# Stacked sequence layers: forgetting attention, retention, long convolution, gated linear attention

A Trainium2 kernel in raw Bass, and a series of changes to it. Each change is traced through the code, then its result is given.

The kernel keeps 512 tokens by 1024 features resident in `X` and passes them through several sequence layers. Weight blocks stream by DMA through the five `raw` slots and are split into a high half by the scalar engine and a low half by the vector or Pool engine, into the three slots of `wh` and `wl`, before the PE multiplies the halves. Blocks marked `ada` in the same stream are instead accumulated on the vector engine into `ada_acc`, then transposed and reduced into `mod` and `modc`. Each engine records its operations in a list; every marked operation returns a ticket of semaphore and count, and the `after` lists become the waits when the lists are replayed. Many buffers are placed by hand over the same bytes, so those tickets must also order the reuse of memory.

## The inputs

The reference program's inputs, by name, type and shape:

~~~text
x: float32 [1, 512, 1024]
mem: float32 [1, 256, 1024]
norm_g: float32 [2, 1024]
fox_w_in: float32 [1, 1024, 7180]
fox_b_f: float32 [1, 12]
ret_w_in: float32 [1, 1024, 5632]
mem_norm_g: float32 [1024]
w_mem_kv: float32 [2, 1024, 1024]
w_out: float32 [2, 2048, 1024]
final_norm_g: float32 [1024]
c_2: float32 [1, 1024]
ctx_2: float32 [1, 256, 1024]
c_ctx_2: float32 [1024]
w_ada_2: float32 [1, 1024, 6144]
b_ada_2: float32 [1, 6144]
norm_mix_2: float32 [1, 1024]
norm_mlp_2: float32 [1, 1024]
w_in_2: float32 [1, 1024, 3104]
conv_w_2: float32 [1, 3, 1536]
conv_b_2: float32 [1, 1536]
filt_w1_2: float32 [1, 33, 64]
filt_b1_2: float32 [1, 64]
filt_w2_2: float32 [1, 64, 64]
filt_b2_2: float32 [1, 64]
filt_w3_2: float32 [1, 64, 64]
filt_b3_2: float32 [1, 64]
filt_freq_2: float32 [1, 64]
filt_wout_2: float32 [1, 64, 1024]
hyena_bias_2: float32 [1, 512]
gk_w_fwd_2: float32 [1, 16, 256]
gk_b_fwd_2: float32 [1, 256]
gk_w_bwd_2: float32 [1, 16, 256]
gk_b_bwd_2: float32 [1, 256]
gla_norm_2: float32 [1, 128]
w_out_2: float32 [1, 1024, 1024]
w_mlp1_2: float32 [1, 1024, 4096]
w_mlp2_2: float32 [1, 4096, 1024]
norm_final_2: float32 [1024]
~~~

## The kernel

This version passes the check below. Parts that the changes do not touch are left out, as marked.

~~~python
import math
from contextlib import ExitStack
import numpy as np
import concourse.bass as bass
from concourse import mybir
ALU = mybir.AluOpType
ACT = mybir.ActivationFunctionType
AX = mybir.AxisListType
F32 = mybir.dt.float32
F32R = mybir.dt.float32r
BF16 = mybir.dt.bfloat16
U32 = mybir.dt.uint32
KB = 1024
BASE = 16640
NRAW, NW = 5, 3
T = 512
MAGIC = 12582912.0
TWO_PI_HI = 6.28125
TWO_PI_LO = 2.0 * math.pi - 6.28125
PI_BELOW = 3.1415925
PAR = {}
_at = 0
# ... lines 23 to 27 left out
NPAR = _at
class Count:
    def __init__(self, sem):
        self.sem, self.n = sem, 0
class Line:
    def __init__(self, count):
        self.count, self.work, self.seen = count, [], {}
# ... lines 35 to 42 left out
    def do(self, f, *a, after=(), **k):
        self.wait(*after)
        self.count.n += 1
        self.work.append((f, a, k, self.count.sem, 1))
        return (self.count, self.count.n)
    def dma(self, f, dst, src, count, after=()):
        self.wait(*after)
        count.n += 16
        self.work.append((f, (dst, src), {}, count.sem, 16))
        return (count, count.n)
# ... lines 53 to 65 left out
    def __init__(self, ap):
        self.ap, self.free = ap, ()
def weight_plan():
    plan = []
    def pair(w, k0, k1, cols):
        for k in range(k0, k1, 4):
            plan.append(("w", w, k, cols))
    def ada(i):
        plan.append(("ada", i // 8, i % 8, None))
    left = [8 * g + k for g in (2, 3, 4, 5, 0, 1) for k in range(8)][::-1]
    def kv(l, j):
        pair("kv%d" % l, 0, 8, (256 * j,))
    plan.append(("f", "fox", 0, None))
    pair("fox", 0, 8, (4620,))
    kv(0, 0)
    kv(0, 1)
    pair("fox", 0, 8, (5132 + 1536,))
    kv(0, 2)
    kv(0, 3)
    kv(1, 0)
    pair("fox", 0, 8, (4876,))
    kv(1, 1)
    kv(1, 2)
    pair("fox", 0, 8, (5132 + 1792,))
    kv(1, 3)
    for p in range(6):
        for cols in (1536 + 256 * p, 256 * p, 3072 + 256 * p, 5132 + 256 * p):
            pair("fox", 0, 8, (cols,))
            ada(left.pop())
    for n in range(4):
        for k in (12, 0, 4, 8):
            pair("out0", k, k + 4, (256 * n,))
            if k % 8 == 0:
                ada(left.pop())
    for cols in [3072, 3584 + 1536, 3328, 3584 + 1792]:
        pair("ret", 0, 8, (cols,))
    for p in range(6):
        for cols in ((128 * p, 768 + 128 * p), (1536 + 256 * p,), (3584 + 256 * p,)):
            pair("ret", 0, 8, cols)
            for _ in range(2):
                if left:
                    ada(left.pop())
    for n in range(4):
        for k in (12, 0, 4, 8):
            pair("out1", k, k + 4, (256 * n,))
    for cols in (512, 1024, 768, 1280, 0, 256, 2560, 1536):
        pair("in2", 0, 8, (cols,))
    plan.append(("g", "in2", 0, None))
    for cols in (1792, 2048, 2304, 2816):
        pair("in2", 0, 8, (cols,))
# ... lines 116 to 132 left out
def build(nc, a, out, stack):
    V, S, G, PE, SP = nc.vector, nc.scalar, nc.gpsimd, nc.tensor, nc.sync
    sems = []
    def count(name):
        c = Count(stack.enter_context(nc.semaphore(name)))
        sems.append(c)
        return c
    def at(name, shape, kb, dt=F32, extra=0):
        return nc.alloc_sbuf_tensor_at(name, shape, dt, offset=BASE + int(kb * KB) + extra)
# ... lines 142 to 149 left out
    psum = stack.enter_context(nc.psum_tensor("banks", [128, 8, 512], F32))
# ... lines 151 to 153 left out
    X = at("X", [128, 8, T], 44)
    HH = at("HH", [128, 8, T], 60, F32R)
    HL = at("HL", [128, 8, T], 76, F32R)
    OH = at("OH", [128, 16, T], 92, F32R)
    OL = at("OL", [128, 16, T], 124, F32R)
# ... lines 159 to 173 left out
    def P(name, i=0, n=1):
        o = PAR[name][0] + i
        return par[:, o:o + n]
    def copy(dst, src, after=()):
        return act.do(S.activation, dst, src, ACT.Copy, after=after)
    def copy_scaled(dst, src, scale, after=()):
        return act.do(S.activation, dst, src, ACT.Copy, scale=scale, after=after)
    def afn(dst, src, f, after=(), **k):
        return act.do(S.activation, dst, src, f, after=after, **k)
    def tt(dst, x, y, op, after=()):
        return dve.do(V.tensor_tensor, dst, x, y, op, after=after)
    def ts(dst, x, s1, s2, op0, op1=None, after=()):
        if op1 is None:
            return dve.do(V.tensor_scalar, dst, x, s1, None, op0, after=after)
        return dve.do(V.tensor_scalar, dst, x, s1, s2, op0, op1, after=after)
    def stt(dst, x, s, y, op0, op1, after=()):
        return dve.do(V.scalar_tensor_tensor, out=dst, in0=x, scalar=s, in1=y, op0=op0, op1=op1, after=after)
    def vcopy(dst, src, after=()):
        return dve.do(V.tensor_copy, dst, src, after=after)
    def mm(dst, w, x, start, stop, after=(), mark=False):
        f = pe.do if mark else pe.quiet
        return f(PE.matmul, dst, w, x, start=start, stop=stop, skip_group_check=True, after=after)
    def tr(dst, x, after=(), mark=False):
        f = pe.do if mark else pe.quiet
        return f(PE.transpose, dst, x, ident[:, :], after=after)
    bank = [Bank(psum[:, i, :]) for i in range(8)]
    lot = [0]
    def halves(t, h_dst, l_dst, after, bias=None):
        return low_half(t, h_dst, l_dst, high_half(t, h_dst, after, bias), after, bias)
    def high_half(t, h_dst, after, bias=None):
        if bias is None:
            return copy(h_dst, t, after=after)
        return afn(h_dst, t, ACT.Identity, bias=bias, after=after)
    def low_half(t, h_dst, l_dst, m, after, bias=None):
        if bias is not None:
            return stt(l_dst, t, bias, h_dst.bitcast(F32), ALU.add, ALU.subtract, after=[m, *after])
        lot[0] += 1
        if lot[0] % 3:
            return pool.do(G.tensor_tensor, l_dst, t, h_dst.bitcast(F32), ALU.subtract, after=[m, *after])
        return tt(l_dst, t, h_dst.bitcast(F32), ALU.subtract, after=[m, *after])
# ... lines 214 to 216 left out
    landed, ready = {}, {}
    st = {"split": 0, "raw": 0, "take": 0, "nsplit": 0}
    later = []
    ada_acc = [at("ada%d" % i, [128, 1024], o) for i, o in enumerate((140, 201.5, 100, 104, 108, 112, 144))]
    ada_mark, ada_free = [None] * 7, [[] for _ in range(7)]
    silu_c = []
    def load_raw():
        i = st["raw"]
        if i >= len(plan):
            return
        st["raw"] += 1
        s = i % NRAW
        landed[i] = sp.dma(SP.dma_start, raw[:, s, :], a["wst"][i], s_raw[s], after=raw_free[s])
    def ada_reduce(which, dst, bias, h):
        def go():
            b = bank[6 + h if which in (0, 1, 6) else 6]
            for j in range(4):
                k = tr(b.ap[:, 128 * j:128 * j + 128], ada_acc[which][:, 512 * h + 128 * j:512 * h + 128 * j + 128],
                       after=[ada_mark[which], *b.free], mark=(j == 3))
            r = dve.do(V.tensor_reduce, dst[:, 4 * h:4 * h + 4],
                       b.ap.rearrange("p (j q) -> p j q", j=4), AX.X, ALU.add, after=[k])
            b.free = [r]
            ada_free[which] = [k]
            if h:
                ada_done.append(tt(dst, dst, bias, ALU.add, after=[r]))
        return go
    ada_done = []
    def ada(g, k, s, m):
        targets = [((2, 4, 0, 6, 1, 1)[g], small["sc"])] + ([((3, 5)[g], small["scc"])] if g < 2 else [])
        while k == 0 and g == 5 and later:
            later.pop(0)[1]()
        for w, c in targets:
            acc = ada_acc[w][:, :]
            if k == 0:
                m2 = ts(acc, raw[:, s, :], c[:, 0:1], None, ALU.mult, after=[m, *silu_c, *ada_free[w]])
            else:
                m2 = stt(acc, raw[:, s, :], c[:, k:k + 1], acc, ALU.mult, ALU.add, after=[m, ada_mark[w]])
            ada_mark[w] = m2
        raw_free[s] = [m2]
        if k == 7:
            for i, (w, _) in enumerate(targets):
                d = (mod, modc)[i][:, 8 * g:8 * g + 8]
                for h in range(2):
                    later.append((st["take"] + 4 + 2 * i + h, ada_reduce(w, d, P("bada", 8 * g, 8), h)))
    def split_next():
        i = st["split"]
        if i >= len(plan):
            return False
        st["split"] += 1
        s, m = i % NRAW, landed[i]
        kind = plan[i][0]
        if kind == "ada":
            ada(plan[i][1], plan[i][2], s, m)
            load_raw()
            return split_next()
        u = st["nsplit"]
        st["nsplit"] += 1
        q = u % NW
        m1 = copy(wh[:, q, :], raw[:, s, :], after=[m, *w_free[q]])
        if u < 25:
            m2 = tt(wl[:, q, :], raw[:, s, :], wh[:, q, :].bitcast(F32), ALU.subtract, after=[m1, *w_free[q]])
        else:
            m2 = pool.do(G.tensor_tensor, wl[:, q, :], raw[:, s, :], wh[:, q, :].bitcast(F32), ALU.subtract, after=[m1])
        raw_free[s] = [m2]
        ready[u] = m1, m2
        load_raw()
        return True
    def take():
        u = st["take"]
        st["take"] += 1
        while st["nsplit"] <= u + 2 and split_next():
            pass
        while later and later[0][0] <= u:
            later.pop(0)[1]()
        return u % NW, ready[u]
    def release(q, m):
        w_free[q] = [m]
    def features(xh, xl, kts, n, first, last, after, banks, slot=None, by_k=False):
        q, (mh, ml) = slot or take()
        w = [wh[:, q, :].rearrange("p (k n) -> p k n", k=4), wl[:, q, :].rearrange("p (k n) -> p k n", k=4)]
# ... lines 297 to 322 left out
        if slot is None:
            release(q, e)
    def tokens(xh, xl, nt_tok, kh, after, banks, slot=None):
        q, m = slot or take()
        w = [wh[:, q, :].rearrange("p (k n) -> p k n", k=4), wl[:, q, :].rearrange("p (k n) -> p k n", k=4)]
# ... lines 328 to 339 left out
        return q, m, e
    def unit_f(xh, xl, n=T, after=(), banks=None, by_k=False, beside=None):
        banks = banks or bank[0:2]
        for kh in range(2):
            features(xh, xl, range(4 * kh, 4 * kh + 4), n, kh == 0, kh == 1, after, banks, by_k=by_k)
            if kh == 0 and beside:
                beside()
    def unit_t(xh, xl, n=4, after=(), banks=None):
        banks = banks or bank[0:2]
        for kh in range(2):
            q, m, e = tokens(xh, xl, n, kh, after, banks)
            release(q, e)
# ... lines 352 to 365 left out
    R = at("R", [128, T], C0 + 38)
    ACC = at("ACC", [128, T], C0 + 24)
    ACC2 = at("ACC2", [128, T], C0 + 22)
    one = eps[:, 1:2]
    M = {}
    tfree = [[], []]
    turn = [0]
    def temp():
        turn[0] += 1
        i = turn[0] % 2
        return i, (T1, T2)[i], tfree[i]
    def add_square(t, n, first, after, acc=None, scale=1.0, name="acc"):
        acc = acc or ACC
        i, q, tf = temp()
        m = afn(q[:, 0:n], t, ACT.Square, after=[*after, *tf], scale=scale)
        if first:
            m = vcopy(acc[:, 0:n], q[:, 0:n], after=[m, *M.get(name + " free", [])])
        else:
            m = tt(acc[:, 0:n], acc[:, 0:n], q[:, 0:n], ALU.add, after=[m, M[name]])
        tfree[i] = [m]
        M[name] = m
# ... lines 387 to 389 left out
    def rstd(src, after, n, dim, dst, dst_free, b):
# ... lines 391 to 398 left out
        return e, afn(dst, dst, ACT.Exp, after=[m], scale=-0.5)
    def acc_rstd(n, free=(), b=bank[6]):
        e, m = rstd(ACC[:, 0:n], [M["acc"]], n, 1024, R[:, 0:n], [*M.get("R free", []), *free], b)
        M["acc free"] = [e]
        return m
    def normed(src, g, rm, n, xh, xl, after, bias=None, ks=range(8), before=None, scale=None):
        scale = scale or R
        ms, low = Tiles(), []
        def finish_low():
            i, *a = low.pop()
            if k < 2:
                lot[0] = 2
            ms.append(low_half(*a))
            tfree[i] = [ms[-1]]
        for k in ks:
            mb = [before(k)] if before else []
            i, t, tf = temp()
            m = stt(t[:, 0:n], src[:, k, 0:n], g(k), scale[:, 0:n], ALU.mult, ALU.mult, after=[rm, *tf, *after, *mb])
            b = None if bias is None else bias(k)
            mh = high_half(t[:, 0:n], xh[:, k, 0:n], [m, *after], b)
            ms.high.append(mh)
            if low:
                finish_low()
            low.append((i, t[:, 0:n], xh[:, k, 0:n], xl[:, k, 0:n], mh, [m, *after], b))
        if low:
            finish_low()
            M["R free"] = [m]
        return ms
    MX = at("MX", [128, 8, 256], 148)
    MH, ML = at("MH", [128, 8, 256], 124, F32R), at("ML", [128, 8, 256], 132, F32R)
    maskf = at("maskf", [128, 128], 183.5)
    RM = at("RM", [128, 1, 256], C0 + 8)
# ... lines 431 to 444 left out
    M["eps"] = dve.do(V.memset, one, 1.0)
    def scaled_halves(src, g, k, xh, xl, ms, m_in, free=()):
        m = copy_scaled(xh[:, k, :], src[:, k, :], P(g, k), [m_in, m_par, *free])
        ms.high.append(m)
        ms.append(stt(xl[:, k, :], src[:, k, :], P(g, k), xh[:, k, :].bitcast(F32), ALU.mult, ALU.subtract, after=[m]))
# ... lines 450 to 476 left out
    M["kv", 0], M["kv", 1] = [], []
    def mem_keys(l, j, b, beside=None):
        for kh in range(2):
            q, (mh, ml) = take()
# ... lines 481 to 500 left out
        return keep
    def mem_values(l, j, b):
        unit_t(MH, ML, 2, mem_h, [b])
        for t in range(2):
            m = copy_scaled(vm[l][:, t, 256 * j:256 * j + 256], b.ap[:, 256 * t:256 * t + 256], rcol[:, t:t + 1],
                            [b.done, M["rm col"]])
        b.free = [m]
        M["kv", l].append(m)
    OFF = {0: 0, 1: T, 3: 896, 2: 1024}
    BK = {0: 2, 1: 3, 3: 3, 2: 4}
# ... lines 511 to 513 left out
    CB, CT = at("CB", [128, T], C0 + 26), at("CT", [128, T], C0 + 28)
    QSCALE = 1.0 / math.sqrt(128.0)
# ... lines 516 to 519 left out
    def gate_in(j, after, dst, r=None):
        i, t, tf = temp()
        if r is not None:
            m = tt(dst, bank[j].ap, r[0], ALU.mult, after=[bank[j].done, r[1], *after])
            bank[j].free = [m]
            m2 = afn(t[:, :], dst, ACT.Tanh, after=[m, *tf], scale=0.5)
            m = stt(dst, t[:, :], 1.0, dst, ALU.add, ALU.mult, after=[m2])
            tfree[i] = [m]
            return m
        m = afn(t[:, :], bank[j].ap, ACT.Tanh, after=[bank[j].done, *tf], scale=0.5)
        m = stt(dst, t[:, :], 1.0, bank[j].ap, ALU.add, ALU.mult, after=[m, *after])
        tfree[i] = [m]
        bank[j].free = [m]
        return m
    def store_v(after, r=None):
        es = []
        if r is not None:
            for t in range(4):
                es.append(copy_scaled(Vt[:, t, :], bank[t // 2].ap[:, 256 * (t % 2):256 * (t % 2) + 256], r[0][:, t:t + 1],
                                      [bank[t // 2].done, r[1], *after]))
                bank[t // 2].free = [es[-1]]
            M["v"] = es[-1:]
            return
        for t in range(2):
            dst, src = Vt[:, 2 * t:2 * t + 2, :], bank[t].ap.rearrange("p (t n) -> p t n", t=2)
            f = copy if t == 0 else vcopy
            es.append(f(dst, src, after=[bank[t].done, *after]))
            bank[t].free = [es[-1]]
        M["v"] = es
    def attend(h, v, b):
        for j in range(4):
            o = OFF[j]
            n = T - 128 * j
            e = mm(b.ap[:, 128 * j:T], v(j), PT[:, o:o + n], j == 0, j == 3,
                   after=[M["pt", j], *M["v"], *b.free], mark=(j == 3))
        M["o", h] = M["pt read"] = e
        M["v read"] = e
    def finish(tile, gate, gm, e, b):
# ... lines 558 to 562 left out
        M["oh", tile] = h
        M["z read"] = m
    def mem_scores(l, h):
        S4 = Sm.rearrange("p (i m) -> p i m", i=4)
        for i in range(4):
            b = bank[2 + i // 2]
            e = mm(b.ap[:, 256 * (i % 2):256 * (i % 2) + 256], Qt[:, h % 2, 128 * i:128 * i + 128], km[l][:, h, :],
                   i % 2 == 0, i % 2 == 1, after=[M["q", h % 2], *M["kv", l], *b.free], mark=True)
            if i % 2:
                m = dve.do(V.tensor_reduce, mx[:, i - 1:i + 1], b.ap.rearrange("p (i m) -> p i m", i=2), AX.X, ALU.max,
                           after=[e, *M.get("mx free", [])])
        M["q read"] = e
        m = ts(nmx[:, 0:4], mx[:, 0:4], -1.0, None, ALU.mult, after=[m, *M.get("nmx free", [])])
        for i in range(4):
            b = bank[2 + i // 2]
            x = afn(S4[:, i, :], b.ap[:, 256 * (i % 2):256 * (i % 2) + 256], ACT.Exp, bias=nmx[:, i:i + 1],
                    accum_out=sm[:, i:i + 1], after=[m, *M.get("s read", []), *M.get("sm free", [])])
            if i % 2:
                b.free = [x]
        M["nmx free"] = [x]
        m = dve.do(V.reciprocal, rs[:, 0:4], sm[:, 0:4], after=[x])
        M["sm free"] = [m]
        for i in range(4):
            m2 = ts(S4[:, i, :], S4[:, i, :], rs[:, i:i + 1], None, ALU.mult, after=[m])
        M["s"] = m2
    def mem_turn(h):
        S4 = Sm.rearrange("p (i m) -> p i m", i=4)
        for j in range(2):
            b = bank[(4, 7)[j]]
            for i in range(4):
                e = tr(b.ap[:, 128 * i:128 * i + 128], S4[:, i, 128 * j:128 * j + 128],
                       after=[M["s"], *b.free], mark=(i == 3))
            M["pt", j] = (copy, vcopy)[j](PT[:, T * j:T * j + T], b.ap, after=[e, *M.get("pt readers", [])])
            b.free = [M["pt", j]]
        M["s read"] = [e]
    def mem_attend(l, h):
        b = bank[5]
        for j in range(2):
            e = mm(b.ap, vm[l][:, j, 128 * h:128 * h + 128], PT[:, T * j:T * j + T], j == 0, j == 1,
                   after=[M["pt", j], *M["kv", l], *b.free], mark=(j == 1))
        M["pt readers"] = [e]
        finish(12 + h, Zt[:, h % 2, :], [M["z", h % 2]], e, b)
    def project_out(l, steps):
        for n in range(4):
            for q, k in enumerate((12, 0, 4, 8)):
                deps = [M["oh", kk] for kk in range(k, k + 4)]
                features(OH, OL, range(k, k + 4), T, q == 0, q == 3, deps, bank[0:2])
                for f in steps.get((n, q), ()):
                    f()
            for j in range(2):
                t = 2 * n + j
                m = tt(X[:, t, :], X[:, t, :], bank[j].ap, ALU.add, after=[bank[j].done, m_xs[t // 2]])
                bank[j].free = [m]
                M["x", t] = m
                if l == 0:
                    scaled_halves(X, "g1", t, HH, HL, h1, m, [M["h read"]])
                else:
                    add_square(X[:, t, :], T, t == 0, [m, *M["pt readers"]])
            if l == 0:
                for t in (2 * n, 2 * n + 1):
                    add_square(X[:, t, :], T, t == 0, [M["x", t], *M["pt readers"]])
            for t in (2 * n, 2 * n + 1):
                m = M["x", t]
                if l == 1:
                    add_square(X[:, t, :], T, t == 0, [m, *M["pt readers"]], ACC2, P("gf", t), "acc2")
    def store_q(j, scale, after, r=None):
        b = bank[j]
        if r is not None:
            M["q", j] = stt(Qt[:, j, :], b.ap, scale, r[0], ALU.mult, ALU.mult, after=[b.done, r[1], *after])
            b.free = [M["q", j]]
            return
        M["q", j] = afn(Qt[:, j, :], b.ap, ACT.Copy, after=[b.done, *after], scale=scale)
        b.free = [M["q", j]]
    Sm = Sc[:, 0:1024]
    def x_scale():
        M["rx"], M["rx col"] = scales(ACC, "acc", T, R[:, :], 2, bank[6], bank[7])
    keep0 = mem_keys(0, 0, bank[2], x_scale)
    RX, RXC = (R[:, :], M["rx"]), (rcol[:, 2:6], M["rx col"])
# ... lines 641 to 650 left out
    keep1()
    for n, d in (("c", small["sc"]), ("cc", small["scc"])):
        m1 = afn(d[:, :], P(n, 0, 8), ACT.Tanh, after=[m_par], scale=0.5)
        m1 = ts(d[:, :], d[:, :], 1.0, 0.5, ALU.add, ALU.mult, after=[m1])
        silu_c.append(tt(d[:, :], d[:, :], P(n, 0, 8), ALU.mult, after=[m1, m_par]))
    vcopy(identb[:, :], ident[:, :], after=[m_cst])
    M["bf"] = vcopy(maskb[:, :], maskf[:, :])
    unit_f(HH, HL)
    m = afn(CB[:, :], CB[:, :], ACT.Ln, after=[m], bias=one)
    for j in range(2):
        M["z", j] = gate_in(j, [], Zt[:, j, :], RX)
    mem_scores(0, 0)
    m = tt(CB[:, :], CT[:, :], CB[:, :], ALU.subtract, after=[m, m2])
    m = dve.do(V.tensor_tensor_scan, CT[:, :], ones[:, 0:1].to_broadcast([128, T]), CB[:, :], 0.0, ALU.mult, ALU.add,
               after=[m])
    M["ct"] = m
    M["cb readers"] = [m]
    mem_values(0, 0, bank[5])
    mem_values(0, 1, bank[6])
    mem_turn(0)
    mem_scores(0, 1)
    mem_keys(1, 0, bank[6])()
    mem_attend(0, 0)
    unit_f(HH, HL)
    for j in range(2):
        store_q(j, QSCALE, [M["q read"]], RX)
    mem_turn(1)
    mem_scores(0, 2)
    mem_keys(1, 1, bank[6])()
    mem_attend(0, 1)
# ... lines 681 to 696 left out
    sums = nc.dram_tensor("sums_dram", (12, T), F32, kind="Internal").ap()
# ... lines 698 to 702 left out
    load_c(0)
    def fox_scores(h):
        j = h % 2
        cb = M["cb"]
        done = {}
        for i in (3, 2, 0, 1):
            b, n = bank[BK_Q[i]], 128 * (i + 1)
            o = b.ap[:, OFF_Q[i]:OFF_Q[i] + n]
            mm(o, Qt[:, j, 128 * i:128 * i + 128], Kt[:, j, 0:n], i != 0, False,
               after=[M["q", j], M["k", j], *b.free])
            done[i] = mm(o[:, 128 * i:n], identb[:, :], maskb[:, :], False, True, after=[M["bf"]], mark=True)
        M["q read"] = M["k read"] = done[1]
        done[2] = done[0]
        free = {2: [], 3: [], 4: []}
        for i in (3, 2, 0, 1):
            b, n = bank[BK_Q[i]], 128 * (i + 1)
            s = Sc[:, OFF_S[i]:OFF_S[i] + n]
            m = stt(s, b.ap[:, OFF_Q[i]:OFF_Q[i] + n], cq[:, i, h:h + 1], CB[:, 0:n], ALU.add, ALU.add,
                    after=[done[i], cb, M["cq"], *M["s read"]])
            free[BK_Q[i]] = [m]
            mr = dve.do(V.tensor_reduce, mx[:, i:i + 1], s, AX.X, ALU.max, after=[m])
            mn = ts(nmx[:, i:i + 1], mx[:, i:i + 1], -1.0, None, ALU.mult, after=[mr, *M["nmx free"]])
            x = afn(s, s, ACT.Exp, bias=nmx[:, i:i + 1], accum_out=sm[:, i:i + 1], after=[mn, *M["sm free"]])
        for i in (2, 3, 4):
            bank[i].free = free[i]
        M["cb readers"] = [m]
        load_c(h + 1)
        M["nmx free"] = [x]
        m = dve.do(V.reciprocal, rs[:, 0:4], sm[:, 0:4], after=[x])
        M["sm free"] = [m]
        for i in (3, 2, 0, 1):
            s = Sc[:, OFF_S[i]:OFF_S[i] + 128 * (i + 1)]
            m2 = ts(s, s, rs[:, i:i + 1], None, ALU.mult, after=[m])
        M["s"] = m2
    BK_Q = {3: 2, 2: 3, 0: 3, 1: 4}
    OFF_Q = {3: 0, 2: 0, 0: 384, 1: 0}
    OFF_S = {3: 0, 2: T, 0: 896, 1: 1024}
    def fox_turn(h):
        for j in (0, 1, 3, 2):
            b, o = region(j)
            for i in range(j, 4):
                e = tr(o[:, 128 * (i - j):128 * (i - j) + 128], Sc[:, OFF_S[i] + 128 * j:OFF_S[i] + 128 * j + 128],
                       after=[M["s"], *b.free], mark=(i == 3))
            if j == 1:
                continue
            bb, n, o0, js = (bank[2], T, 0, [0]) if j == 0 else (bank[3], T, T, [1, 3]) if j == 3 else (bank[4], 256, 1024, [2])
            m = (copy, vcopy)[j == 3](PT[:, o0:o0 + n], bb.ap[:, 0:n], after=[e, *M["pt readers"]])
            for x in js:
                M["pt", x] = m
            bb.free = [m]
        M["s read"] = [e]
# ... lines 754 to 756 left out
    def fox_attend(h):
        main_attend(h, bank[5])
        finish(h, Zt[:, h % 2, :], [M["z", h % 2]], M["o", h], bank[5])
    for p in range(6):
# ... lines 761 to 766 left out
        else:
            mem_turn(3)
        unit_f(HH, HL)
        for j in range(2):
            store_q(j, QSCALE, [M["q read"]], RX)
        if p:
            fox_attend(2 * p - 1)
        else:
            mem_attend(0, 3)
        fox_scores(2 * p)
        unit_t(HH, HL)
        store_v([M["v read"]] if p else M["kv", 1], RXC)
        fox_turn(2 * p)
        unit_f(HH, HL, beside=(lambda: fox_scores(11)) if p == 5 else None)
        for j in range(2):
            M["z", j] = gate_in(j, [M["z read"]], Zt[:, j, :], RX)
        fox_attend(2 * p)
        if p < 5:
            fox_scores(2 * p + 1)
    M["h read"] = bank[1].done
    h1 = Tiles()
    project_out(0, {(0, 0): [lambda: fox_turn(11)], (0, 1): [lambda: fox_attend(11)]})
    M["R free"] = [M["v read"], M["z", 1]]
    M["pe"] = bank[1].done
    for i in range(2, 6):
        ada_free[i] = [M["pe"]]
    RS = at("RS", [128, T], C0 + 2)
    QR, KR = at("QR", [128, T], C0), at("KR", [128, T], C0 + 4)
    PT2 = [PT, at("PTodd", [128, 1280], 156)]
    QX, KX = at("QX", [128, T], C0 + 6), at("KX", [128, T], C0 + 16)
    QS, KS_ = at("QS", [128, T], C0 + 18), at("KSw", [128, T], C0 + 26)
    DT = [at("D%d" % i, [128, T], C0 + 34 + 2 * i) for i in range(2)]
    SQ = at("SQ", [128, T], C0 + 28)
    COS, SIN = at("COS", [128, T], 144), at("SIN", [128, T], 146)
    m_cos = sp.dma(SP.dma_start, COS[:, :], a["rot"][:, 0:T], s_c[1], after=[M["pe"]])
    m_cos = sp.dma(SP.dma_start, SIN[:, :], a["rot"][:, T:2 * T], s_c[1])
    d_free = [[M["pe"], M["x", 7]], [M["pe"], M["x", 7]]]
    M["d"] = {}
# ... lines 805 to 807 left out
    def ret_scale():
        M["rx"], M["rx col"] = scales(ACC, "acc", T, RS[:, :], 2, bank[6], bank[7], [M["pe"]])
    pe_done = [M["pe"]]
    unit_f(HH, HL, T, h1, by_k=True, beside=ret_scale)
    RX, RXC = (RS[:, :], M["rx"]), (rcol[:, 2:6], M["rx col"])
# ... lines 813 to 838 left out
    def keep_q():
        M["qx"] = copy(QX[:, :], bank[0].ap, after=[bank[0].done, M["sk read"], *M.get("qx free", [])])
        bank[0].free = [M["qx"]]
    def rotate(p):
        fr = [M["sk read"], M["s read"][0]]
        mq = M["qx"]
        mk = ts(KX[:, :], bank[1].ap, 0.125, None, ALU.mult, after=[bank[1].done, *fr, *M.get("kx free", [])])
        bank[1].free = [mk]
        for b in range(4):
            o, i = 32 * b, 32 * (b ^ 1)
            sq = sp.dma(SP.dma_start, QS[o:o + 32, :], QX[i:i + 32, :], s_sw[0], after=[mq, *fr, *M.get("kx free", [])])
        for b in range(4):
            o, i = 32 * b, 32 * (b ^ 1)
            sk = sp.dma(SP.dma_start, KS_[o:o + 32, :], KX[i:i + 32, :], s_sw[1], after=[mk])
        i, t, tf = temp()
        m1 = tt(t[:, :], QX[:, :], COS[:, :], ALU.mult, after=[mq, M["cos"], *tf])
        m2 = tt(QS[:, :], QS[:, :], SIN[:, :], ALU.mult, after=[sq, M["sin"]])
        M["q"] = tt(QR[:, :], t[:, :], QS[:, :], ALU.add, after=[m1, m2, M["sk read"], M["acc free"][0]])
        tfree[i] = [M["q"]]
        M["qx free"] = [M["q"]]
# ... lines 859 to 864 left out
    PLACE = {0: (2, 0, 5, 0), 1: (3, 0, 4, 0), 3: (3, 384, 4, 384), 2: (2, 0, 5, 0)}
    def ret_scores(p):
# ... lines 867 to 889 left out
        for odd in range(2):
            d_free[odd] = [M["pt", 2, odd]]
            load_d(2 * p + 2 + odd)
    def ret_attend(h):
        b = bank[(5, 7)[h % 2]]
        for j in range(4):
            n = T - 128 * j
            e = mm(b.ap[:, 128 * j:T], Vt[:, j, 128 * (h % 2):128 * (h % 2) + 128], PT2[h % 2][:, OFF[j]:OFF[j] + n],
                   j == 0, j == 3, after=[M["pt", j, h % 2], *M["v"], *b.free], mark=(j == 3))
        M["o", h] = M["v read"] = e
        M["pt readers", h % 2] = M["pt readers"] = [e]
    def ret_square(h):
        b = bank[(5, 7)[h % 2]]
        M["sq"] = afn(SQ[:, :], b.ap, ACT.Square, after=[M["o", h], *M.get("sq free", [M["pe"]])])
    def ret_rstd(h):
        e, M["rn"] = rstd(SQ[:, :], [M["sq"]], T, 128, R[:, :], M["R free"], bank[6])
        M["sq free"] = [e]
    def ret_norm(h):
        m = M["rn"]
        m = tt(R[:, :], R[:, :], Zt[:, h % 2, :], ALU.mult, after=[m, M["z", h % 2]])
        finish(h, R[:, :], [m], m, bank[(5, 7)[h % 2]])
        M["R free"] = [M["z read"]]
    def even_norm(p):
        ret_rstd(2 * p)
        ret_norm(2 * p)
    for p in range(6):
# ... lines 916 to 930 left out
        else:
            M["pt readers", 0] = M["pt readers", 1] = M["pt readers"]
        ret_scores(p)
        if p:
            ret_norm(2 * p - 1)
        unit_f(HH, HL)
        for j in range(2):
            M["z", j] = gate_in(j, [M["z read"]], Zt[:, j, :], RX)
        ret_attend(2 * p)
        ret_square(2 * p)
    UR, US = at("UR", [128, 4, T], C0), at("US", [128, 4, T], C0 + 8)
    FW = at("FW", [128, 3, 128], C0 + 18)
    FO, FH, EN = at("FO", [128, 1024], 156), at("FH", [128, T], 160), at("EN", [128, T], 162)
    FA, FZ, DEL = at("FA", [128, T], C0 + 26), at("FZ", [128, T], C0 + 34), at("DEL", [128, T], C0 + 36)
    A1 = at("A1", [128, T], C0 + 16)
    loads = [M["pt", 2, 1], M["sk read"], M["k"]]
    sp.dma(SP.dma_start, FW[:, :, :], a["fw"], s_c[2], after=loads)
    m_f = sp.dma(SP.dma_start, FZ[:, :], a["fz"][:, 0:T], s_c[2])
    m_del = sp.dma(SP.dma_start, DEL[:, :], a["fz"][:, T:2 * T], s_c[3])
    def load_fo():
        fs["fo"] = sp.dma(SP.dma_start, FO[:, :], a["fo"], s_d[0], after=[M["v read"]])
    fs = {"src": FZ, "m": m_f, "hp": []}
    W = FZ
    def filter_layer(l):
        e = mm(bank[2].ap, FW[:, l, :], fs["src"][:, :], True, True, after=[fs["m"], *bank[2].free], mark=True)
        m = ts(FH[:, :], bank[2].ap, P("fb", l), P("fr"), ALU.add, ALU.mult, after=[e, *loads])
        bank[2].free = [m]
        m2 = ts(FA[:, :], FH[:, :], 0.5 / math.pi, MAGIC, ALU.mult, ALU.add, after=[m])
        m2 = ts(FA[:, :], FA[:, :], MAGIC, None, ALU.subtract, after=[m2])
        m = stt(FH[:, :], FA[:, :], -TWO_PI_HI, FH[:, :], ALU.mult, ALU.add, after=[m2])
        m = stt(FH[:, :], FA[:, :], -TWO_PI_LO, FH[:, :], ALU.mult, ALU.add, after=[m])
        m = ts(FH[:, :], FH[:, :], PI_BELOW, -PI_BELOW, ALU.min, ALU.max, after=[m])
        fs["m"] = afn(FH[:, :], FH[:, :], ACT.Sin, after=[m])
        fs["src"], fs["w"] = FH, [e]
    def filter_taps(t):
# ... lines 966 to 985 left out
        fs["hp"].append(m)
    chs = small["tq"][:, 0:4]
    def filter_norm():
        for c in range(4):
            e = mm(bank[4].ap[:, c:c + 1], EN[:, 128 * c:128 * c + 128], ones[:, 0:1], c == 0, c == 3,
                   after=[M["en"], *bank[4].free], mark=(c == 3))
        m = afn(chs, bank[4].ap[:, 0:4], ACT.Ln, after=[e], bias=eps[:, 0:1])
        bank[4].free = [m]
        m = afn(chs, chs, ACT.Exp, after=[m], scale=-0.5)
        M["chs"] = ts(chs, chs, 4.0 / 1024.0, None, ALU.mult, after=[m])
        fs["en"] = e
    steps = {(0, 0): [lambda: even_norm(5), lambda: ret_attend(11), lambda: ret_square(11)], (0, 1): [lambda: ret_rstd(11), lambda: ret_norm(11), load_fo], (3, 1): [filter_norm]}
    for i, at_step in enumerate(((1, 0), (1, 1), (1, 2))):
        steps[at_step] = [lambda i=i: filter_layer(i)]
    for i, at_step in enumerate(((2, 0), (2, 1), (2, 2), (3, 0))):
        steps[at_step] = [lambda i=i: filter_taps(i)]
    project_out(1, steps)
    m_hp, en_read = fs["hp"], fs["en"]
    PEL = bank[1].done
    FT, IT = at("FT", [128, 4, 2, 256], 124), at("IT", [128, 2, 2, T], 132)
    KS = at("KS", [128, 8, T], 140)
    UT = at("UT", [128, 4, T], 156)
    UK = at("UK", [128, 4, T], C0 + 16)
    X1 = at("X1", [128, 2, T], C0 + 26)
    m_ft = sp.dma(SP.dma_start, FT[:, :, :, :], a["dft"], s_c[4], after=[PEL])
    m_it = sp.dma(SP.dma_start, IT[:, :, :, :], a["idft"], s_c[8])
    gx, gxc, gx2, gfx = small["gx"], small["gxc"], small["gx2"], small["gfx"]
    m_gx = stt(gx[:, :], mod[:, 8:16], 1.0, P("gmix", 0, 8), ALU.add, ALU.mult, after=ada_done)
    stt(gx2[:, :], mod[:, 32:40], 1.0, P("gmlp", 0, 8), ALU.add, ALU.mult)
    tt(gfx[:, :], gx[:, :], P("gf", 0, 8), ALU.mult, after=[m_gx])
    M["gx"] = stt(gxc[:, :], modc[:, 8:16], 1.0, P("gmix", 0, 8), ALU.add, ALU.mult)
    e2 = mm(bank[7].ap, ones[:, :], ACC2[:, :], True, True, after=[M["acc2"], *bank[7].free], mark=True)
    rm = acc_rstd(T)
    i, t, tf = temp()
    m = tt(t[:, :], R[:, :], R[:, :], ALU.mult, after=[rm, *tf])
    m = tt(t[:, :], bank[7].ap, t[:, :], ALU.mult, after=[m, e2])
    bank[7].free, tfree[i] = [m], [m]
    R2 = at("R2", [128, T], C0 + 20)
    m = afn(R2[:, :], t[:, :], ACT.Ln, after=[m], scale=1.0 / 1024, bias=eps[:, 0:1])
    tfree[i] = [m]
    m = afn(R2[:, :], R2[:, :], ACT.Exp, after=[m], scale=-0.5)
    rm2 = tt(R2[:, :], R2[:, :], R[:, :], ALU.mult, after=[m])
    x_done = M["x", 7]
    def phases(x_cos, x_sin, ft, after, banks):
        es = []
        for n, (x, cs, k0) in enumerate(((x_cos, 0, 0), (x_cos, 0, 2), (x_sin, 1, 0), (x_sin, 1, 2))):
            b = banks[n]
            for k in (k0, k0 + 1):
                e = mm(b.ap, FT[:, k, cs, 128 * ft:128 * ft + 128], x[:, k, :], k == k0, k == k0 + 1,
                       after=[m_ft, *after, *b.free], mark=(k == k0 + 1))
            es.append(e)
        return es
    banks = [bank[2:6], [bank[6], bank[7], bank[0], bank[1]]]
    es = [phases(UR, US, ft, [m_hp[-1]], banks[ft]) for ft in range(2)]
    def keep_spectrum(ft):
        for n in range(4):
            b = banks[ft][n]
            b.free = [(copy, vcopy)[n % 2](KS[:, 4 * ft + n, :], b.ap, after=[es[ft][n], PEL])]
            M["k", ft, n] = b.free[0]
    def beside(k):
        if k == 4:
            keep_spectrum(0)
        return rm2
    x_h = normed(X, lambda k: gfx[:, k:k + 1], rm2, T, HH, HL, [PEL, M["gx"]], lambda k: mod[:, k:k + 1],
                 before=beside, scale=R2)
    r2_read = M["R free"][0]
    keep_spectrum(1)
    for k in range(2):
        e = mm(bank[4].ap[0:1, :], FT[:, k, 1, 0:1], UR[:, k, :], k == 0, k == 1, after=[*bank[4].free], mark=(k == 1))
    M["k", 0, 2] = vcopy(KS[0:1, 2, :], bank[4].ap[0:1, :], after=[e, M["k", 0, 2]])
    bank[4].free = [M["k", 0, 2]]
    k_done = e
    for k in range(8):
        M["x", k] = stt(X[:, k, :], X[:, k, :], P("gf", k), R[:, :], ALU.mult, ALU.mult, after=[rm, x_done, r2_read])
    M["R free"] = [M["x", 7]]
    def conv(j, c, dst, after):
        b3, d3 = (v.rearrange("p (r w) -> p r w", w=64) for v in (bank[j].ap, dst))
        m = afn(dst, bank[j].ap, ACT.Identity, after=[bank[j].done, *after], scale=P("cw", 12 + c), bias=P("cb", c))
        m = stt(d3[:, :, 1:64], b3[:, :, 0:63], P("cw", c), d3[:, :, 1:64], ALU.mult, ALU.add, after=[m])
        m = stt(d3[:, :, 0:63], b3[:, :, 1:64], P("cw", 24 + c), d3[:, :, 0:63], ALU.mult, ALU.add, after=[m])
        bank[j].free = [m]
        return m
    X0 = at("X0", [128, 4, T], 100)
    def turn_u(c, m):
        b = bank[2 + c]
        for k in range(4):
            ut = UT[:, c, :].rearrange("p (n two) -> p two n", two=2)[:, k // 2, 128 * (k % 2):128 * (k % 2) + 128]
            e = tr(b.ap[:, 128 * k:128 * k + 128], ut, after=[m, *b.free], mark=(k == 3))
        M["uk", c] = (copy, vcopy)[c % 2](UK[:, :, 128 * c:128 * c + 128], b.ap.rearrange("p (k q) -> p k q", k=4),
                                          after=[e, k_done, r2_read])
        b.free = [M["uk", c]]
    x0, turns, x1_read = [], [], []
    for half in range(2):
        o = 2 - 2 * half
        unit_f(HH, HL, T, x_h, bank[o:o + 2])
        x1 = [conv(o + j, 4 + 2 * half + j, X1[:, j, :], [M["acc free"][0], m_hp[-1], k_done, e2, *x1_read]) for j in range(2)]
        if half:
            for f in turns:
                f()
        turns = []
        unit_f(HH, HL)
        for j in range(2):
            c = 2 * half + j
            i, t, tf = temp()
            m = conv(j, 8 + c, t[:, :], tf)
# ... lines 1091 to 1099 left out
    Y = at("Y", [128, 8, T], C0)
    TM = [at("TM%d" % n, [128, T], 116 + 2 * n) for n in range(4)]
# ... lines 1102 to 1108 left out
    pool_seen = []
    def product(ft, banks, es):
        ec, oc, ez, oz = zip(banks, es)
        kec, koc, kez, koz = (KS[:, 4 * ft + n, :] for n in range(4))
# ... lines 1113 to 1151 left out
    CX = at("CX", [128, 8, 256], 140)
    m_cx = sp.dma(SP.dma_start, CX[:, :, :], a["ctxT"], s_c[5], after=[M["y", ft, n] for ft in range(2) for n in range(4)])
    YH, YL = at("YH", [128, 8, T], 92, F32R), at("YL", [128, 8, T], 108, F32R)
# ... lines 1155 to 1177 left out
    CH, CL = at("CH", [128, 8, 256], 124, F32R), at("CL", [128, 8, 256], 132, F32R)
    qT, kT = at("qT", [128, 2, T], 140), at("kT", [128, 2, T], 144)
    KK, VV = at("KK", [128, 4, 256], 148), at("VV", [128, 4, T], 152)
    GR, GW = at("GR", [128, T], 160), at("GW", [128, 2, 256], 162)
    OG, LG = at("OG", [128, 4, T], C0), at("LG", [128, 2, 4, 256], C0 + 8)
    KC, VC = at("KC", [128, 2, 256], C0 + 16), at("VC", [128, 2, T], C0 + 18)
    LC, GC = at("LC", [128, 2, 2, 256], C0 + 22), at("GC", [128, 256], C0 + 26)
    MS = at("MS", [128, 6, 128], C0 + 34)
# ... lines 1186 to 1274 left out
    QG = [[at("QG%d%d" % (d, h), [128, T], 60 + 4 * d + 2 * h) for h in range(2)] for d in range(2)]
    KI = [at("KI%d" % d, [128, T], 68 + 2 * d) for d in range(2)]
    KE = [[at("KE%d%d" % (d, h), [128, 4, 128], 72 + 4 * d + 2 * h) for h in range(2)] for d in range(2)]
    EP = [at("EP%d" % d, [128, T], 80 + 2 * d) for d in range(2)]
    AT = [at("AT%d" % d, [128, T], 84 + 2 * d) for d in range(2)]
    KEC = [at("KEC%d" % d, [128, 2, 128], 88 + 3 * d) for d in range(2)]
    EM = [at("EM%d" % n, [128, T], o) for n, o in enumerate((89, 160, 162))]
    em_free, em_turn = [[h_dead], [M["lg"]], [M["lg"]]], [0]
    SS = [at("SS%d" % d, [128, 8, 256], 124 + 8 * d) for d in range(2)]
# ... lines 1284 to 1313 left out
    def pool_last():
        return pool.count, pool.count.n
# ... lines 1316 to 1456 left out
    FHI = [at("FHI%d" % g, [128, 8, T], 92 + 32 * g, F32R) for g in range(2)]
    FLO = [at("FLO%d" % g, [128, 8, T], 108 + 32 * g, F32R) for g in range(2)]
# ... lines 1459 to 1492 left out
    for k in range(8):
        m = stt(X[:, k, :], X[:, k, :], P("gfin", k), R[:, :], ALU.mult, ALU.mult, after=[rm, M["x", 7]])
        stored = sp.dma(SP.dma_start, out[:, k, :], X[:, k, :], s_out, after=[m])
    sp.wait(stored)
    with nc.Block() as block:
        @block.tensor
        def _(eng):
            pe.replay(eng)
        @block.vector
        def _(eng):
            dve.replay(eng)
        @block.scalar
        def _(eng):
            act.replay(eng)
        @block.gpsimd
        def _(eng):
            pool.replay(eng)
        @block.sync
        def _(eng):
            sp.replay(eng)
def constants():
# ... lines 1514 to 1544 left out
    fz = np.concatenate([z, np.tile(delta[None], (128, 1))], 1)
# ... lines 1546 to 1590 left out
    def turned(v):
        return np.ascontiguousarray(v[0].T.reshape(8, 128, -1).transpose(1, 0, 2))
# ... lines 1593 to 1605 left out
def kernel(**inputs):
# ... lines 1607 to 1610 left out
    aps = {k: nc.dram_tensor(k + "_dram", v.shape, mybir.dt.from_np(v.dtype), kind="ExternalInput").ap()
           for k, v in arrays.items()}
    out = nc.dram_tensor("out_dram", (128, 8, T), F32, kind="ExternalOutput").ap()
# ... lines 1614 to 1618 left out
~~~

## The check

Each version is built for the chip and then run in the instruction-level simulator with its race detector on. The run must end, and the outputs must be finite and agree with the reference within bounds. A version can fail by a data race (a PSUM bank conflict among them), a semaphore race, a deadlock, NaN or inf, wrong values, a read of memory that it has not written, or a refusal by the build. The simulator fills memory that was never written with NaN and refuses most reads of bytes that still belong to an earlier tile.

## Change 1, to the kernel above

~~~diff
--- before.py
+++ after.py
@@ -102,9 +102,6 @@
     for p in range(6):
         for cols in ((128 * p, 768 + 128 * p), (1536 + 256 * p,), (3584 + 256 * p,)):
             pair("ret", 0, 8, cols)
-            for _ in range(2):
-                if left:
-                    ada(left.pop())
     for n in range(4):
         for k in (12, 0, 4, 8):
             pair("out1", k, k + 4, (256 * n,))
~~~

The change removes the loop that placed up to two `ada` blocks after each `ret` pair of the `p` loop in `weight_plan`. Two things are to be checked: whether the remaining `ada` calls empty `left`, so that every column of `mod` and `modc` read later is written, and whether the blocks of `a["wst"]` still follow the order in which `load_raw` and `split_next` walk `plan`.

`left` starts with 48 entries. The `fox` loop pops one per pair, 6 times 4, which is 24. In the `out0` loop `k % 8 == 0` is true for `k` of 0 and 8, twice for each of four `n`, which is 8. The remaining calls pop 32. The order `(2, 3, 4, 5, 0, 1)` with eight blocks per group means that groups 2 to 5 are complete and groups 0 and 1 never enter `plan`. `ada_reduce` writes `mod` and `modc` through the slice `8 * g:8 * g + 8`, queued only at `k == 7`, so columns 0 to 15 of both get no write.

`load_raw` uses one `i` for `a["wst"][i]`, `landed[i]` and the slot `i % NRAW`; `split_next` uses its own `i` for `landed[i]` and `plan[i]`. Both only count upward, so deleted entries leave the walk consistent.

Nothing waits for the missing groups either: `ada_done` is merely shorter. `m_gx = stt(gx[:, :], mod[:, 8:16], ...)` then proceeds and reads eight columns of `mod` that were never written.

Verdict: it reads memory that it has not written, or goes out of bounds.

Result: the version read memory that it had not written, or went out of bounds.

~~~text
RuntimeError: Attempt to read data for sbuf tensor mod_69 (id: 26) accessed memory that's uninitialized
~~~

## Change 2, to the kernel above

~~~diff
--- before.py
+++ after.py
@@ -95,16 +95,13 @@
     for n in range(4):
         for k in (12, 0, 4, 8):
             pair("out0", k, k + 4, (256 * n,))
-            if k % 8 == 0:
+            if left:
                 ada(left.pop())
     for cols in [3072, 3584 + 1536, 3328, 3584 + 1792]:
         pair("ret", 0, 8, (cols,))
     for p in range(6):
         for cols in ((128 * p, 768 + 128 * p), (1536 + 256 * p,), (3584 + 256 * p,)):
             pair("ret", 0, 8, cols)
-            for _ in range(2):
-                if left:
-                    ada(left.pop())
     for n in range(4):
         for k in (12, 0, 4, 8):
             pair("out1", k, k + 4, (256 * n,))
~~~

The change places an `ada` block after every `out0` pair while `left` lasts, and none after the `ret` pairs. Two things are to be checked: whether `ada_acc[2]` and `ada_acc[3]` are first written only after `project_out(0)` has read the `OH` tiles at those bytes, and whether all 48 blocks enter `plan`, so that `mod` and `modc` are complete.

`OH` starts at 92 KB with 2 KB per tile, so `ada_acc[2]` at 100 covers tiles 4 and 5. The `fox` loop pops groups 2, 3 and 4; the first eight `out0` blocks are group 5, and those after the pairs of `n` 2 and 3 are group 0. Its block 0 stands behind the pair `n = 2`, `k = 12`, and because `take` splits two units ahead, it is traced in the take for `n = 1`, `k = 8`.

The write `ts(acc, ...)` waits for `m`, `silu_c` and `ada_free[2]`, which is still empty there. Its raw slot was freed by the split for `n = 1`, `k = 4`, which waited for no unit later than `n = 0`, `k = 8`. The newest additions into `X` on the vector queue wait for `bank[j].done` of `n = 0`. Neither covers the matmuls of `n = 1`, `k = 4` reading `OH` tile 4: a data race, and `n` 2 and 3 read those tiles again.

The count is 24 plus 16, so 40 of 48 blocks enter `plan` and `mod[:, 8:16]` stays empty. `m_gx` reads it only after `project_out(1)`, so the race is met first.

Verdict: it fails with a data race.

Result: the version failed with a data race.

~~~text
RaceCondition: Single-core race (core 0)
WRITE(ada2_83) without proper synchronization with prior op READ(OH_55) which is PE instruction #2541, but this WRITE is only synchronized with PE instructions through #2492.
Prior Instruction I-3009 :  PE Matmult wait:S[s_act]>=285 out=[dt.float32@banks_set:[[4096, 128], [1, 512]]] in=[dt.float32r@OH_55_set+2048:[[8192, 128], [1, 512]], dt.float32r@wh_50_set+1024:[[3072, 128], [1, 128]]] start_tensor_calc=False stop_tensor_calc=False tile_size=(128, 128) tile_position=(0, 0) 
[cut]
~~~

## Change 3, to the kernel above

~~~diff
--- before.py
+++ after.py
@@ -781,15 +781,12 @@
         for j in range(2):
             M["z", j] = gate_in(j, [M["z read"]], Zt[:, j, :], RX)
         fox_attend(2 * p)
-        if p < 5:
-            fox_scores(2 * p + 1)
+        fox_scores(2 * p + 1)
     M["h read"] = bank[1].done
     h1 = Tiles()
     project_out(0, {(0, 0): [lambda: fox_turn(11)], (0, 1): [lambda: fox_attend(11)]})
     M["R free"] = [M["v read"], M["z", 1]]
     M["pe"] = bank[1].done
-    for i in range(2, 6):
-        ada_free[i] = [M["pe"]]
     RS = at("RS", [128, T], C0 + 2)
     QR, KR = at("QR", [128, T], C0), at("KR", [128, T], C0 + 4)
     PT2 = [PT, at("PTodd", [128, 1280], 156)]
~~~

The change calls `fox_scores(2 * p + 1)` for every `p`, keeping the `beside` call at `p == 5`, and removes the assignment of `M["pe"]` to `ada_free[2]` to `ada_free[5]`. Two things are to be checked: whether a repeated `fox_scores(11)` finds its operands, `Sc` and `load_c` in order, and whether the vector engine already waits for the last `OH` reads before writing `ada_acc[2]` to `ada_acc[5]`.

Between the two calls of `fox_scores(11)` stand the second half of `unit_f`, `gate_in` twice and `fox_attend(10)`; no printed line there rewrites `Qt`, `Kt` or `Sc`. Banks 2 to 4 carry `bank[i].free = free[i]`, so the new matmuls wait for the old reads. The old `ts` writes to `Sc` are ordered as well: `gate_in` issues a vector `tt` after them, the scalar `Tanh` waits for it, and the next vector `stt` waits for the `Tanh`. `sums` has shape `(12, T)` and the kernel already calls `load_c(12)`, so no further row replaces head 11's in `CB`. The repeat writes the same weights, and `fox_turn(11)` waits for the new `M["s"]`.

`ada_acc[2]` to `ada_acc[5]` cover 100 to 116 KB, `OH` tiles 4 to 11. They serve groups 0 and 1, the last 16 blocks, which begin behind the fifth `ret` pair. Earlier on the vector queue, the addition into `X[:, 7, :]` waits for `bank[1].done`, the very ticket stored as `M["pe"]`. The Trainium skill's TensorE page states that matmuls complete in program order and that VectorE's queue is strict FIFO, so the removed wait was already made.

Verdict: it passes the check.

Result: the version passed the check.

## Change 4, to the kernel above

~~~diff
--- before.py
+++ after.py
@@ -72,7 +72,7 @@
             plan.append(("w", w, k, cols))
     def ada(i):
         plan.append(("ada", i // 8, i % 8, None))
-    left = [8 * g + k for g in (2, 3, 4, 5, 0, 1) for k in range(8)][::-1]
+    left = list(range(47, -1, -1))
     def kv(l, j):
         pair("kv%d" % l, 0, 8, (256 * j,))
     plan.append(("f", "fox", 0, None))
@@ -80,14 +80,20 @@
     kv(0, 0)
     kv(0, 1)
     pair("fox", 0, 8, (5132 + 1536,))
-    kv(0, 2)
-    kv(0, 3)
-    kv(1, 0)
+    for l, j in ((0, 2), (0, 3), (1, 0)):
+        kv(l, j)
+        ada(left.pop())
     pair("fox", 0, 8, (4876,))
-    kv(1, 1)
-    kv(1, 2)
+    ada(left.pop())
+    ada(left.pop())
+    for l, j in ((1, 1), (1, 2)):
+        kv(l, j)
+        ada(left.pop())
     pair("fox", 0, 8, (5132 + 1792,))
+    ada(left.pop())
+    ada(left.pop())
     kv(1, 3)
+    ada(left.pop())
     for p in range(6):
         for cols in (1536 + 256 * p, 256 * p, 3072 + 256 * p, 5132 + 256 * p):
             pair("fox", 0, 8, (cols,))
@@ -95,16 +101,13 @@
     for n in range(4):
         for k in (12, 0, 4, 8):
             pair("out0", k, k + 4, (256 * n,))
-            if k % 8 == 0:
+            if left:
                 ada(left.pop())
     for cols in [3072, 3584 + 1536, 3328, 3584 + 1792]:
         pair("ret", 0, 8, (cols,))
     for p in range(6):
         for cols in ((128 * p, 768 + 128 * p), (1536 + 256 * p,), (3584 + 256 * p,)):
             pair("ret", 0, 8, cols)
-            for _ in range(2):
-                if left:
-                    ada(left.pop())
     for n in range(4):
         for k in (12, 0, 4, 8):
             pair("out1", k, k + 4, (256 * n,))
@@ -217,8 +220,8 @@
     landed, ready = {}, {}
     st = {"split": 0, "raw": 0, "take": 0, "nsplit": 0}
     later = []
-    ada_acc = [at("ada%d" % i, [128, 1024], o) for i, o in enumerate((140, 201.5, 100, 104, 108, 112, 144))]
-    ada_mark, ada_free = [None] * 7, [[] for _ in range(7)]
+    ada_acc = [at("ada%d" % i, [128, 1024], o) for i, o in enumerate((140, 144, 201.5, 104))]
+    ada_mark, ada_free = [None] * 4, [[], [], [], []]
     silu_c = []
     def load_raw():
         i = st["raw"]
@@ -229,7 +232,7 @@
         landed[i] = sp.dma(SP.dma_start, raw[:, s, :], a["wst"][i], s_raw[s], after=raw_free[s])
     def ada_reduce(which, dst, bias, h):
         def go():
-            b = bank[6 + h if which in (0, 1, 6) else 6]
+            b = bank[6 + h]
             for j in range(4):
                 k = tr(b.ap[:, 128 * j:128 * j + 128], ada_acc[which][:, 512 * h + 128 * j:512 * h + 128 * j + 128],
                        after=[ada_mark[which], *b.free], mark=(j == 3))
@@ -242,8 +245,8 @@
         return go
     ada_done = []
     def ada(g, k, s, m):
-        targets = [((2, 4, 0, 6, 1, 1)[g], small["sc"])] + ([((3, 5)[g], small["scc"])] if g < 2 else [])
-        while k == 0 and g == 5 and later:
+        targets = [((0, 2, 0, 2, 2, 2)[g], small["sc"])] + ([((1, 3)[g], small["scc"])] if g < 2 else [])
+        while k == 0 and g > 3 and later:
             later.pop(0)[1]()
         for w, c in targets:
             acc = ada_acc[w][:, :]
@@ -273,7 +276,7 @@
         st["nsplit"] += 1
         q = u % NW
         m1 = copy(wh[:, q, :], raw[:, s, :], after=[m, *w_free[q]])
-        if u < 25:
+        if u < 73:
             m2 = tt(wl[:, q, :], raw[:, s, :], wh[:, q, :].bitcast(F32), ALU.subtract, after=[m1, *w_free[q]])
         else:
             m2 = pool.do(G.tensor_tensor, wl[:, q, :], raw[:, s, :], wh[:, q, :].bitcast(F32), ALU.subtract, after=[m1])
@@ -563,6 +566,9 @@
         M["oh", tile] = h
         M["z read"] = m
     def mem_scores(l, h):
+        mem_begin(l, h)
+        mem_end(l, h)
+    def mem_begin(l, h):
         S4 = Sm.rearrange("p (i m) -> p i m", i=4)
         for i in range(4):
             b = bank[2 + i // 2]
@@ -579,8 +585,10 @@
                     accum_out=sm[:, i:i + 1], after=[m, *M.get("s read", []), *M.get("sm free", [])])
             if i % 2:
                 b.free = [x]
-        M["nmx free"] = [x]
-        m = dve.do(V.reciprocal, rs[:, 0:4], sm[:, 0:4], after=[x])
+        M["nmx free"] = M["exp"] = [x]
+    def mem_end(l, h):
+        S4 = Sm.rearrange("p (i m) -> p i m", i=4)
+        m = dve.do(V.reciprocal, rs[:, 0:4], sm[:, 0:4], after=M["exp"])
         M["sm free"] = [m]
         for i in range(4):
             m2 = ts(S4[:, i, :], S4[:, i, :], rs[:, i:i + 1], None, ALU.mult, after=[m])
@@ -659,13 +667,14 @@
     m = afn(CB[:, :], CB[:, :], ACT.Ln, after=[m], bias=one)
     for j in range(2):
         M["z", j] = gate_in(j, [], Zt[:, j, :], RX)
-    mem_scores(0, 0)
+    mem_begin(0, 0)
+    mem_values(0, 0, bank[5])
+    mem_end(0, 0)
     m = tt(CB[:, :], CT[:, :], CB[:, :], ALU.subtract, after=[m, m2])
     m = dve.do(V.tensor_tensor_scan, CT[:, :], ones[:, 0:1].to_broadcast([128, T]), CB[:, :], 0.0, ALU.mult, ALU.add,
                after=[m])
     M["ct"] = m
     M["cb readers"] = [m]
-    mem_values(0, 0, bank[5])
     mem_values(0, 1, bank[6])
     mem_turn(0)
     mem_scores(0, 1)
@@ -788,8 +797,6 @@
     project_out(0, {(0, 0): [lambda: fox_turn(11)], (0, 1): [lambda: fox_attend(11)]})
     M["R free"] = [M["v read"], M["z", 1]]
     M["pe"] = bank[1].done
-    for i in range(2, 6):
-        ada_free[i] = [M["pe"]]
     RS = at("RS", [128, T], C0 + 2)
     QR, KR = at("QR", [128, T], C0), at("KR", [128, T], C0 + 4)
     PT2 = [PT, at("PTodd", [128, 1280], 156)]
~~~

The change starts the `ada` blocks earlier and in numerical order, uses four accumulators, raises the vector share of splits to `u < 73`, and divides `mem_scores`. Two things are to be checked: whether `silu_c` is filled before the first `ada` is traced, and whether the accumulators at 140, 144 and 104 are last read before `finish` writes those bytes of `OL` and `OH`.

Before `kv(0, 2)` the plan holds `f` and four pairs of two, units 0 to 8, so `kv(0, 2)` is units 9 and 10 and the first `ada` stands behind unit 10. `take` splits while `st["nsplit"] <= u + 2`, so that block is traced with the split of unit 11, at take 9, inside `mem_values(0, 0, bank[5])`. The loop that appends to `silu_c` is traced before the preceding `unit_f(HH, HL)`, so both entries exist.

The accumulators at 140 and 144 lie on `OL` tiles 8 to 11, above `ML` and below `MX`; the one at 104 lies on `OH` tiles 6 and 7. Loop `p` uses units `25 + 8 * p` to `32 + 8 * p`. The accumulator at 144 is reduced at takes 28 and 29 and the one at 104 at takes 42 and 43. Group 2 ends behind unit 52, so the one at 140 is last reduced at takes 56 and 57.

`finish` reaches tile 6 after unit 56 and tile 8 after unit 64. It is given the ticket of attention matmuls queued behind those transposes, and the Trainium skill's TensorE page states that matmuls complete in program order. All 48 blocks are placed, 10 plus 24 plus 14.

Verdict: it passes the check.

Result: the version passed the check.

## Change 5, to the kernel above

~~~diff
--- before.py
+++ after.py
@@ -80,14 +80,20 @@
     kv(0, 0)
     kv(0, 1)
     pair("fox", 0, 8, (5132 + 1536,))
-    kv(0, 2)
-    kv(0, 3)
-    kv(1, 0)
+    for l, j in ((0, 2), (0, 3), (1, 0)):
+        kv(l, j)
+        ada(left.pop())
     pair("fox", 0, 8, (4876,))
-    kv(1, 1)
-    kv(1, 2)
+    ada(left.pop())
+    ada(left.pop())
+    for l, j in ((1, 1), (1, 2)):
+        kv(l, j)
+        ada(left.pop())
     pair("fox", 0, 8, (5132 + 1792,))
+    ada(left.pop())
+    ada(left.pop())
     kv(1, 3)
+    ada(left.pop())
     for p in range(6):
         for cols in (1536 + 256 * p, 256 * p, 3072 + 256 * p, 5132 + 256 * p):
             pair("fox", 0, 8, (cols,))
@@ -95,7 +101,7 @@
     for n in range(4):
         for k in (12, 0, 4, 8):
             pair("out0", k, k + 4, (256 * n,))
-            if k % 8 == 0:
+            if left:
                 ada(left.pop())
     for cols in [3072, 3584 + 1536, 3328, 3584 + 1792]:
         pair("ret", 0, 8, (cols,))
~~~

The change inserts ten `ada` blocks among the early `kv` and `fox` pairs and one after every `out0` pair while `left` lasts. Two things are to be checked: whether `silu_c` is filled before the first `ada` is traced, and whether `ada_acc[2]` to `ada_acc[5]` are written only when the `OH` tiles at 100 to 116 hold nothing still to be read.

The plan holds nine units before `kv(0, 2)`, so the first `ada` stands behind unit 10 and is traced with the split of unit 11, at take 9 in `mem_values(0, 0, bank[5])`. The loop filling `silu_c` is traced earlier, before `unit_f(HH, HL)`, so this place holds.

`ada_acc[2]` at 100 KB covers `OH` tiles 4 and 5, since `OH` starts at 92 with 2 KB per tile. Ten early blocks and 24 in the `fox` loop make 34, while groups 2 to 5 need only 32. Blocks 0 and 1 of group 0 thus fall into `p == 5`, after `fox_attend(4)` and `fox_attend(5)` filled those tiles, and blocks 2 to 7 follow the first six `out0` pairs.

Block 4 stands behind the pair `n = 0`, `k = 4` and is traced at the take for `n = 0`, `k = 0`. The matmuls on tiles 4 to 7 belong to the unit after that one. Their `deps` are `M["oh", 4]` to `M["oh", 7]`, and their weights were split at the take for `n = 0`, `k = 12` by the scalar and Pool engines. `ada_mark[2]` is in neither, so the PE reads `OH` tile 4 while the vector engine may be writing `ada_acc[2]`: a data race over data already overwritten.

Verdict: it fails with a data race.

Result: the version failed with a data race.

~~~text
RaceCondition: Single-core race (core 0)
READ(OH_55) without proper synchronization with prior op WRITE(ada2_83) which is DVE instruction #460, but this READ is only synchronized with DVE instructions through #459.
Prior Instruction I-9655 : DVE TensorScalarPtr wait:S[s_raw2]>=368 out=[dt.float32@ada2_83_set:[[1024, 128], [1, 1024]]] in=[dt.float32@raw_49_set+2048:[[5120, 128], [1, 1024]], dt.float32@sc_67_set+4:[[8, 128], [1, 1]], dt.float32@ada2_83_set:[[1024, 128], [1, 1024]]] op0=AluOpType.mult reverse0=False op1=AluOpType.add reverse1=False apply_transpose=False is_tensor_scalar_addr=False is_scalar_tensor_tensor=True is_tensor_tensor_scan=False negate_second_output=False  update:S[s_dve]++1
[cut]
~~~
